# A change to a kernel

A Trainium2 kernel in Tile. Each change is traced through the code before it is run; then its result is given, and at the end why.

## The inputs

From the reference program:

~~~python
D_MODEL = 2048
BATCH = 1
SEQ = 256
DEPTH = 1
CHUNK = 64
Q_BLOCK = 128
ROPE_THETA = 500000.0
EPS = 1e-6
NEG_INF = -1e30
N_BRANCHES = 2
MLA_HEADS = 8
MLA_NOPE = 128
MLA_ROPE = 64
MLA_V = 128
MLA_Q_RANK = 512
MLA_KV_RANK = 256
DSA_HEADS = 8
DSA_KV_HEADS = 2
DSA_GROUP = DSA_HEADS // DSA_KV_HEADS
DSA_HEAD_DIM = 128
DSA_ROT = DSA_HEAD_DIM // 4
IDX_HEADS = 16
IDX_DIM = 64
IDX_ROT = IDX_DIM // 4
DSA_TOPK_MAX = 256
PEER_HEADS = 8
PEER_N_KEYS = 128
PEER_N_EXPERTS = PEER_N_KEYS * PEER_N_KEYS
PEER_KEY_DIM = 128
PEER_TOPK = 16
PEER_TOKEN_BLOCK = 128
IN_SIZES = (
    MLA_Q_RANK,
    MLA_KV_RANK,
    MLA_ROPE,
    DSA_HEADS * DSA_HEAD_DIM,
    DSA_KV_HEADS * DSA_HEAD_DIM,
    DSA_KV_HEADS * DSA_HEAD_DIM,
    IDX_HEADS * IDX_DIM,
    IDX_DIM,
    IDX_HEADS,
    N_BRANCHES * D_MODEL,
)
IN_WIDTH = sum(IN_SIZES)
D_MIX = D_MODEL
MLSTM_WIDTH = D_MIX // 2
MLSTM_HEADS = 4
MLSTM_HEAD_DIM = MLSTM_WIDTH // MLSTM_HEADS
MLSTM_CHUNK = 128
CONV_WIDTH = 4
def setup_inputs(seed=0):
    out = dict(first_inputs(seed))
    for name, value in second_inputs(seed + 1).items():
        if name != "x":
            out[name + "_2"] = value
    return out
def setup_inputs(seed=0):
    import zlib
    import numpy as np
    out = dict(_drawn_inputs(seed))
    spreads = {}
    factors = {}
    for name, (base, spread) in spreads.items():
        noise = np.random.default_rng([zlib.crc32(name.encode()), seed]).standard_normal(out[name].shape)
        drawn = base * np.exp(spread * noise) if base else spread * noise
        out[name] = __import__('jax').numpy.asarray(drawn.astype(out[name].dtype))
    for name, factor in factors.items():
        out[name] = (out[name] * factor).astype(out[name].dtype)
    return out
~~~

## The kernel

This version passes the check below. Parts that the changes do not touch are left out, as marked.

~~~python
from contextlib import ExitStack
import numpy as np
import concourse.bass as bass
import concourse.tile as tile
from concourse import mybir
dt = mybir.dt
F32, F32R, F16, U32, I32 = dt.float32, dt.float32r, dt.float16, dt.uint32, dt.int32
AF = mybir.ActivationFunctionType
OP = mybir.AluOpType
AX = mybir.AxisListType
P = 128
T = 256
TB = 2
D = 2048
KD = D // P
EPS = 1e-6
LOW = -3.0e38
SOON = 800
class Ctx:
    def __init__(self, ctx, tc):
        self.tc, self.nc = tc, tc.nc
        nc = self.nc
        pool = lambda name, bufs, **kw: ctx.enter_context(tc.tile_pool(name=name, bufs=bufs, **kw))
        self.const = pool("const", 1)
        self.state = pool("state", 1)
        self.wp = pool("weights", 2)
        self.ps = pool("psum", 2, space=bass.MemoryType.PSUM)
        it = self.const.tile([P, P], F32, name="iota_f")
# ... lines 29 to 31 left out
        self.ident = self.const.tile([P, P], F32, name="ident")
        nc.vector.tensor_scalar(self.ident, it, 0.0, None, op0=OP.is_equal)
        self.iota = self.const.tile([P, P], F16, name="iota_h")
        nc.gpsimd.iota(self.iota, pattern=[[1, P]], base=0, channel_multiplier=0,
                       allow_small_or_imprecise_dtypes=True)
        self.half_pi = self.const.tile([P, 1], F32, name="half_pi")
        nc.vector.memset(self.half_pi, float(np.pi / 2))
        self.x = self.state.tile([P, TB, D], F32, name="x")
        self.sq = self.state.tile([P, TB, 4], F32, name="x_sq")
        self.sq2 = self.state.tile([P, TB, 4], F32, name="x_sq2")
        self.twice, self.first, self.normed, self.z = False, {}, {}, {}
        self.bg = []
        self.late = []
        self.credit = 0.0
        self.fine = 0
    def defer(self, fn):
        self.late.append(fn)
    def flush(self):
        late, self.late = self.late, []
        for fn in late:
            fn()
    def load_x(self, src):
        for c in range(4):
            for tb in range(TB):
                cc = slice(c * 512, (c + 1) * 512)
                self.nc.sync.dma_start(self.x[:, tb, cc], src[tb * P:(tb + 1) * P, cc])
                self.square(self.x[:, tb, cc], self.sq[:, tb, c:c + 1])
    def square(self, src, dst):
        junk = self.ps.tile([P, 512], F32, name="ps_u", bufs=2)
        self.nc.scalar.activation(junk, src, AF.Square, accum_out=dst)
    def add_x(self, tb, c, ps, last=True):
        xx = self.x[:, tb, c * 512:(c + 1) * 512]
        self.nc.vector.tensor_tensor(xx, xx, ps, op=OP.add)
        if last:
            self.square(xx, self.sq[:, tb, c:c + 1])
    def sum_sq(self, tb, sq):
        ss = self.wp.tile([P, 1], F32, name="ss", bufs=4)
        self.nc.vector.tensor_reduce(ss, sq[:, tb], AX.X, OP.add)
        return ss
    def gained(self, tb, c, gb, zt):
        cc = slice(c * 512, (c + 1) * 512)
        o = self.x[:, tb, cc]
        if c < 2:
            self.nc.gpsimd.tensor_tensor(o, o, gb[:, cc], op=OP.mult)
            z = o
        else:
            z = zt[:, tb, (c - 2) * 512:(c - 1) * 512]
            self.z[tb, c] = z
            self.nc.vector.tensor_tensor(z, o, gb[:, cc], op=OP.mult)
            self.nc.gpsimd.tensor_tensor(o, o, gb[:, cc], op=OP.mult)
        self.square(z, self.sq2[:, tb, c:c + 1])
    def norm_steps(self, tb):
        v = self.nc.vector
        rs = self.wp.tile([P, 1], F32, name="rs_r", bufs=3)
        ss = self.sum_sq(tb, self.sq)
        yield
        if self.twice:
            s2 = self.sum_sq(tb, self.sq2)
            e = self.wp.tile([P, 1], F32, name="rs_e", bufs=2)
            v.tensor_scalar(e, ss, EPS / D, EPS * EPS, op0=OP.mult, op1=OP.add)
            yield from self.rsqrt_steps(rs, s2, 1.0 / D, e)
            self.first[tb] = ss
        else:
            yield from self.rsqrt_steps(rs, ss, 1.0 / D)
        n = self.wp.tile([P, D], F32, name="normed", tag="big", bufs=2)
        for c in range(4):
            cc = slice(c * 512, (c + 1) * 512)
            v.tensor_scalar(n[:, cc], self.z.pop((tb, c), self.x[:, tb, cc]), rs, None, op0=OP.mult)
            yield
        self.normed[tb] = n
    def norm_begin(self, tb):
        for _ in self.norm_steps(tb):
            pass
    def step(self, n):
        self.credit = min(self.credit, 0.0) + n
        idle = 0
        while self.credit > 0 and idle < len(self.bg):
            lane = self.bg.pop(0)
            try:
                took = next(lane)
            except StopIteration:
                continue
            self.bg.append(lane)
            self.credit -= took
            idle = 0 if took else idle + 1
    def lane(self):
        chain = []
        def run():
            while True:
                while not chain:
                    yield 0
                x = chain.pop(0)
                if x is None:
                    return
                yield from x
        self.bg.append(run())
        return chain
    def drain(self):
        while self.bg:
            self.credit = 0.0
            self.step(1)
    def weights(self, src, n=D, pool=0):
        nc = self.nc
        raw = self.wp.tile([P, D], F32, name="w_raw", bufs=2)
        nc.sync.dma_start(raw[:, :n], src)
        hi = self.wp.tile([P, D], F32R, name="w_hi", bufs=2)
        lo = self.wp.tile([P, D], F32R, name="w_lo", bufs=2)
        m = n - pool
        parts = 2 if self.fine > 0 else 1
        self.fine -= 1
        for i in range(parts):
            a, b = n * i // parts, n * (i + 1) // parts
            nc.scalar.copy(hi[:, a:b], raw[:, a:b])
        if pool:
            nc.gpsimd.tensor_tensor(lo[:, m:n], raw[:, m:n], hi[:, m:n].bitcast(F32), op=OP.subtract)
        for i in range(parts):
            a, b = m * i // parts, m * (i + 1) // parts
            nc.vector.tensor_tensor(lo[:, a:b], raw[:, a:b], hi[:, a:b].bitcast(F32), op=OP.subtract)
        return hi, lo
    def products(self, items, left, half=None):
        def mm(out, w, h, start, stop):
            a, b = (w, h) if left else (h, w)
            self.nc.tensor.matmul(out, lhsT=a, rhs=b, start=start, stop=stop)
        for i, (out, w, h, start, stop) in enumerate(items):
            mm(out, w[0], h[0], start, False)
            mm(out, w[0], h[1], False, False)
            if half and 4 * i >= 3 * len(items):
                half()
                half = None
        for out, w, h, start, stop in items:
            mm(out, w[1], h[0], False, stop)
    def row_products(self, ps, wh, wl, hh, hl, ks, n, tbs=range(TB), first=0, last=KD - 1, half=None):
        cut = lambda p, j: p[:, j * n:(j + 1) * n]
        tt = lambda tb: slice(tb * P, (tb + 1) * P)
        self.products([(ps[tb], (cut(wh, j), cut(wl, j)), (hh[:, k, tt(tb)], hl[:, k, tt(tb)]), k == first, k == last)
                       for j, k in enumerate(ks) for tb in tbs], False, half)
    def split(self, hi, lo, src):
        self.nc.scalar.copy(hi, src)
        self.nc.vector.tensor_tensor(lo, src, hi.bitcast(F32), op=OP.subtract)
    def rstd(self, src, n, name):
        nc = self.nc
        junk = self.wp.tile([P, D], F32, name="junk", tag="big", bufs=2)
        ss = self.wp.tile([P, 1], F32, name=name, tag="rs", bufs=2)
        nc.scalar.activation(junk[:, :n], src, AF.Square, accum_out=ss)
        return self.rsqrt(ss, 1.0 / n)
    def rsqrt_steps(self, out, ss, scale, eps=EPS):
        v = self.nc.vector
        m, q = (self.wp.tile([P, 1], F32, name=nm, bufs=3) for nm in ("rs_m", "rs_q"))
        v.tensor_scalar(m, ss, scale, eps, op0=OP.mult, op1=OP.add)
        yield
        v.tensor_scalar(q.bitcast(I32), m.bitcast(I32), 1, None, op0=OP.logical_shift_right)
# ... lines 183 to 186 left out
        for _ in range(3):
# ... lines 188 to 191 left out
    def rsqrt(self, ss, scale):
        r = self.wp.tile([P, 1], F32, name="rs_r", bufs=3)
        for _ in self.rsqrt_steps(r, ss, scale):
            pass
        return r
    def hT(self):
        return (self.state.tile([P, KD, T], F32R, name="hT_hi"),
                self.state.tile([P, KD, T], F32R, name="hT_lo"))
    def norm_T(self, g):
        with self.tc.high_priority(SOON):
            return self.norm_T_now(g)
    def norm_T_now(self, g):
        nc = self.nc
        gt = self.wp.tile([P, KD], F32, name="gain_col", bufs=1)
        nc.gpsimd.dma_start(gt, g)
        hh, hl = self.hT()
        def turn(tb):
            n = self.normed.pop(tb)
            tt = slice(tb * P, (tb + 1) * P)
            for c in range(4):
                ps = self.ps.tile([P, 4, P], F32, name="ps_v", bufs=4)
                for j in range(4):
                    nc.tensor.transpose(ps[:, j], n[:, (4 * c + j) * P:(4 * c + j + 1) * P], self.ident)
                for j in range(4):
                    k = 4 * c + j
# ... lines 217 to 220 left out
        for tb in range(TB):
# ... lines 222 to 226 left out
            def scale():
                for tb in range(TB):
                    r = self.rsqrt(self.first[tb], 1.0 / D)
                    for c in range(4):
                        o = self.x[:, tb, c * 512:(c + 1) * 512]
                        nc.vector.tensor_scalar(o, o, r, None, op0=OP.mult)
                        yield 0.4
# ... lines 234 to 236 left out
SEL = 16
QP = 768
UP = 768
UN = 14
S0 = 2.8
G0 = 6
NH = 8
HK = NH * SEL
GS = 2.0 ** 15
def peer(K, g, wq, keys, u, v, g_out, dst=None, later=None):
    nc, ctx = K.nc, ExitStack()
    nq = wq.shape[0]
    split_heads = nq == NH
    rp = ctx.enter_context(K.tc.tile_pool(name="route", bufs=1))
    kt = rp.tile([P, keys.shape[1], P], F32, name="keysT", tag="acts", bufs=4)
    nc.gpsimd.dma_start(kt, keys)
    hh, hl = K.norm_T(g)
    i1T = rp.tile([P, T], F32, name="i1T")
    i2T = rp.tile([P, T], F16, name="i2T")
    gh = rp.tile([P, T], F16, name="g_hi")
    gl = rp.tile([P, T], F16, name="g_lo")
    iota16 = rp.tile([P, SEL], F32, name="iota16")
    nc.vector.tensor_copy(iota16, K.iota[:, :SEL])
    vals = rp.tile([P, TB, 2 * NH, SEL], F32, name="vals")
    idx = rp.tile([P, TB, 2 * NH, SEL], U32, name="idx")
    def top16(vals, idx, s):
        nc.vector.max(vals[:, 0:8], s)
        nc.vector.max_index(idx[:, 0:8], vals[:, 0:8], s)
        nc.vector.match_replace(s, vals[:, 0:8], s, LOW)
        nc.vector.max(vals[:, 8:16], s)
        nc.vector.max_index(idx[:, 8:16], vals[:, 8:16], s)
    def first_tops(S, hp):
        for tb in range(TB):
            top16(vals[:, tb, hp], idx[:, tb, hp], S[:, tb])
            yield 1.0
    def cols(ps, w):
        K.products([(ps, [p[:, k * P:(k + 1) * P] for p in w], (hh[:, k], hl[:, k]), k == 0, k == KD - 1)
                    for k in range(KD)], True)
    chain = K.lane()
    def scores(q, qt):
        halves = 2 if split_heads else 1
        sp = [K.ps.tile([P, TB, P], F32, name="ps_g", bufs=2) for _ in range(halves)]
        for tb in range(TB):
            tt = slice(tb * P, (tb + 1) * P)
            if split_heads:
                for h in range(2):
                    nc.tensor.matmul(sp[h][:, tb], lhsT=qt[h * 64:(h + 1) * 64, tt],
                                     rhs=kt[h * 64:(h + 1) * 64, q], start=True, stop=True)
            else:
                nc.tensor.matmul(sp[0][:, tb], lhsT=qt[:, tt], rhs=kt[:, q % 2], start=True, stop=True)
        for h in range(halves):
            S = rp.tile([P, TB, P], F32, name="scores", bufs=2)
            nc.scalar.copy(S, sp[h])
            chain.append(first_tops(S, halves * q + h))
    last = None
    for q in range(nq):
        w = K.weights(wq[q], pool=QP)
        ps = K.ps.tile([P, T], F32, name="ps_u", bufs=2)
        cols(ps, w)
        qt = rp.tile([P, T], F32, name="qT", bufs=2)
        nc.scalar.copy(qt, ps)
        if last:
            scores(*last)
        last = (q, qt)
        K.step(3.0 if split_heads else 2.0)
    ready = [False] * TB
    RECTS = ((0, 1, 16), (1, 3, 8), (4, 4, 4), (8, 8, 2))
    NC = sum(n * m for _, n, m in RECTS)
    def routing(tb):
        v3, i3 = vals[:, tb], idx[:, tb]
        idf = i3.bitcast(F32)
        nc.vector.tensor_copy(idf, i3)
        v4 = v3.rearrange("p (h two) k -> p h two k", two=2)
        i4 = idf.rearrange("p (h two) k -> p h two k", two=2)
        cand = K.wp.tile([P, NH, NC], F32, name="cand", tag="big", bufs=2)
        o = 0
        for a0, n, m in RECTS:
            B = [P, NH, n, m]
# ... lines 315 to 319 left out
        tv = rp.tile([P, NH, SEL], F32, name="tv")
        ti = rp.tile([P, NH, SEL], U32, name="ti")
# ... lines 322 to 324 left out
        new = lambda name, d=F32: rp.tile([P, NH, SEL], d, name=name)
# ... lines 326 to 345 left out
        sm = rp.tile([P, NH], F32, name="sm")
        v.tensor_reduce(sm, dif, AX.X, OP.add)
        v.reciprocal(sm, sm)
        G = dif
# ... lines 350 to 352 left out
        for half, pf in enumerate((p_, m1)):
            oh = K.wp.tile([P, NH, SEL, SEL], F32, name="oh", tag="big", bufs=2)
# ... lines 355 to 361 left out
        idx2 = rp.tile([P, 2, HK], F32, name="idx2")
# ... lines 363 to 365 left out
        ps = K.ps.tile([P, 4, P], F32, name="ps_g", bufs=2)
# ... lines 367 to 376 left out
    NJ = 64
    TG = 8
    st = {}
    def gates(r, on_pool):
        def prepare(t0):
            oh1 = K.wp.tile([P, TG, P], F16, name="oh1", tag="two_a", bufs=2)
# ... lines 383 to 385 left out
            oh2 = rp.tile([P, TG, NJ], F16, name="oh2", bufs=2)
# ... lines 387 to 389 left out
            rh = rp.tile([P, TG, NJ], F16, name="rh", bufs=2)
            rl = rp.tile([P, TG, NJ], F16, name="rl", bufs=2)
            nc.vector.tensor_tensor(rh, oh2, b2(gh), op=OP.mult)
            nc.vector.tensor_tensor(rl, oh2, b2(gl), op=OP.mult)
            return oh1, rh, rl
        def use(t0, oh1, rh, rl):
            ps = K.ps.tile([P, TG, NJ], F32, name="ps_g", bufs=2)
            for t in range(TG):
                nc.tensor.matmul(ps[:, t], lhsT=oh1[:, t], rhs=rh[:, t], start=True, stop=False)
                nc.tensor.matmul(ps[:, t], lhsT=oh1[:, t], rhs=rl[:, t], start=False, stop=True)
            for q in range(4):
                nd = min(max(st["done"] - 16 * q, 0), 16)
                src = lambda a, b: ps[:, :, 16 * q + a:16 * q + b].rearrange("p t j -> p j t")
                dst = lambda a, b: st["A"][q][:, a:b, t0:t0 + TG]
                if nd:
                    nc.vector.scalar_tensor_tensor(dst(0, nd), src(0, nd), 1.0 / GS, dst(0, nd),
                                                   op0=OP.mult, op1=OP.mult)
                if nd < 16:
                    nc.scalar.activation(dst(nd, 16), src(nd, 16), AF.Copy, scale=1.0 / GS)
            st["groups"] = t0 // TG + 1
        last = None
        for t0 in range(0, T, TG):
            while not ready[t0 // P]:
                if last:
                    use(*last)
                    last = None
                yield 0
            new = prepare(t0)
            yield 1.8 + 0.17 * (TG - on_pool)
            if last:
                use(*last)
                yield 0.9
            last = (t0,) + new
        use(*last)
        yield 0.9
    scores(*last)
    chain += [routing(0), routing(1), None]
    for r in range(2):
        st.update(done=0, groups=0, A=[rp.tile([P, 16, T], F32, name="acts", tag="acts", bufs=4) for _ in range(4)])
        K.bg.append(gates(r, 8 if r else G0))
        for jp in range(NJ // 2):
            if r == 0 and st["groups"] == T // TG and later is not None:
                K.bg.append(later)
                later = None
            ps = K.ps.tile([P, 2, T], F32, name="ps_u", bufs=2)
            for jj in range(2):
                if jp == NJ // 2 - 1 and jj:
                    K.fine = 3
                w = K.weights(u[r * NJ + jp * 2 + jj], pool=UP if r == 0 and jp < UN else 0)
                cols(ps[:, jj], w)
                K.step(1.5 if r else S0)
            a = st["A"][jp // 8][:, (2 * jp) % 16:(2 * jp) % 16 + 2]
            tg = st["groups"] * TG
            if tg:
                tmp = K.wp.tile([P, 2, T], F32, name="act_tmp", tag="two_b", bufs=2)
# ... lines 445 to 449 left out
        while st["groups"] < T // TG:
            K.credit = 0.0
            K.step(1)
        if later is not None:
            K.bg.append(later)
            later = None
        end, zt = r == 1, None
        if end:
            gb = K.wp.tile([P, D], F32, name="gain", tag="big", bufs=2)
            nc.gpsimd.dma_start(gb, bass.AP(tensor=g_out.tensor, offset=g_out.offset, ap=[[0, P], [1, D]]))
        for dh in range(2):
            acc = [[K.ps.tile([P, 512], F32, name="ps_v", bufs=4) for _ in range(2)] for _ in range(TB)]
            def tile_v(jp):
                wh, wl = K.weights(v[dh, r * NJ // 2 + jp])
                a = st["A"][jp // 8][:, (2 * jp) % 16:(2 * jp) % 16 + 2]
                ch = K.wp.tile([P, 2, T], F32R, name="coef_hi", tag="two_a", bufs=2)
                cl = K.wp.tile([P, 2, T], F32R, name="coef_lo", tag="two_b", bufs=2)
                K.split(ch, cl, a)
                def mm(tbs, cs):
                    at = lambda jj, c: slice(jj * 1024 + c * 512, jj * 1024 + (c + 1) * 512)
                    tt = lambda tb: slice(tb * P, (tb + 1) * P)
                    K.products([(acc[tb][c], (wh[:, at(jj, c)], wl[:, at(jj, c)]), (ch[:, jj, tt(tb)], cl[:, jj, tt(tb)]),
                                 jp == 0 and jj == 0, jp == NJ // 2 - 1 and jj == 1)
                                for jj in range(2) for tb in tbs for c in cs], False)
                return mm
            def add(tb, c):
                C = 2 * dh + c
                K.add_x(tb, C, acc[tb][c], end)
                if end and dst is None:
                    K.gained(tb, C, gb, zt)
                elif end and dh == 0:
                    o = K.x[:, tb, C * 512:(C + 1) * 512]
                    nc.gpsimd.tensor_tensor(o, o, gb[:, C * 512:(C + 1) * 512], op=OP.mult)
# ... lines 483 to 486 left out
            if pair:
                K.fine = 4
                if dst is None:
                    K.twice = True
                    zt = rp.tile([P, TB, 1024], F32, name="gained", tag="acts", bufs=4)
# ... lines 492 to 513 left out
NEG = -1.0e30
TWO_PI_SCALES = (2.0 ** 22, 2.0 ** 11, 1.0)
ROUND = 1.5 * 2.0 ** 23
def two_pi_parts(scale, n=4):
# ... lines 518 to 520 left out
    for _ in range(n):
# ... lines 522 to 526 left out
        p = Fraction(int(rest * Fraction(2) ** -e)) * Fraction(2) ** e
        parts.append(float(p))
        rest -= p
    return parts
def reduce_angle(K, r, n, scales=TWO_PI_SCALES):
    nc = K.nc
    for s in scales:
        nc.vector.tensor_scalar(n, r, 1.0 / (2.0 * np.pi * s), ROUND, op0=OP.mult, op1=OP.add)
        nc.vector.tensor_scalar(n, n, ROUND, None, op0=OP.subtract)
        for c in two_pi_parts(s):
            nc.vector.scalar_tensor_tensor(r, n, -c, r, op0=OP.mult, op1=OP.add)
        yield 2
    nc.vector.tensor_scalar(r, r, 3.1415925, -3.1415925, op0=OP.min, op1=OP.max)
def mix1(K, I):
    nc, tc, ctx = K.nc, K.tc, ExitStack()
    mp = ctx.enter_context(tc.tile_pool(name="mix1", bufs=1))
    wt = lambda shape, name, bufs=2, dtype=F32, tag=None: mp.tile(shape, dtype, name=name, tag=tag or name, bufs=bufs)
    b8 = lambda shape, name, dtype=F32: mp.tile(shape, dtype, name=name, tag="b8", bufs=5)
    ps_g = lambda shape: K.ps.tile(shape, F32, name="ps_g", bufs=2)
    ps_u = lambda shape: K.ps.tile(shape, F32, name="ps_u", bufs=2)
    ps_v = lambda shape: K.ps.tile(shape, F32, name="ps_v", bufs=4)
    perm = wt([P, 3, P], "perm", 1)
    nc.gpsimd.dma_start(perm, I["rope_perm"])
    NF = 33
    inv = wt([NF, 1], "inv", 1)
    nc.gpsimd.dma_start(inv, I["rope_inv"])
    posi = K.wp.tile([NF, T], I32, name="posi", tag="two_a", bufs=2)
    pap = I["positions"]
    nc.gpsimd.dma_start(posi, bass.AP(tensor=pap.tensor, offset=pap.offset, ap=[[0, NF], [1, T]]))
    gq = K.wp.tile([P, 512], F32, name="gq", tag="two_b", bufs=2)
    nc.gpsimd.dma_start(gq, bass.AP(tensor=I["mla_q_norm_g"].tensor, offset=I["mla_q_norm_g"].offset, ap=[[0, P], [1, 512]]))
    gkv = K.wp.tile([P, 256], F32, name="gkv", tag="two_b", bufs=2)
    nc.gpsimd.dma_start(gkv, bass.AP(tensor=I["mla_kv_norm_g"].tensor, offset=I["mla_kv_norm_g"].offset, ap=[[0, P], [1, 256]]))
    mask = wt([P, TB, T], "mask", 1)
    nc.vector.memset(mask, 0.0)
    nc.vector.memset(mask[0:64, 0, 64:P], NEG)
    nc.vector.memset(mask[0:64, 1, 192:T], NEG)
    hh, hl = K.norm_T(I["norm_mix_g"])
    fsel = K.wp.tile([NF, 3, P], F32, name="rope_sel", tag="big", bufs=2)
    nc.gpsimd.dma_start(fsel, I["rope_sel"])
    cosF = wt([P, 3, T], "cosF", 1)
    sinF = wt([P, 3, T], "sinF", 1)
    def tables():
        buf = K.wp.tile([NF, 4, T], F32, name="angles", tag="big", bufs=2)
        r, n, c, s = (buf[:, k] for k in range(4))
        nc.vector.tensor_copy(r, posi)
        nc.vector.tensor_scalar(r, r, inv, None, op0=OP.mult)
# ... lines 574 to 578 left out
        for kind in range(3):
            ps = ps_g([P, 2, T])
            for k, src in enumerate((c, s)):
                nc.tensor.matmul(ps[:, k], lhsT=fsel[:, kind], rhs=src, start=True, stop=True)
            nc.scalar.copy(cosF[:, kind], ps[:, 0])
            nc.scalar.copy(sinF[:, kind], ps[:, 1])
            yield 1
    def rows(src, n, kg, step=2):
        ps = [ps_v([P, 512]) for _ in range(TB)]
        for i in range(KD // kg):
            wh, wl = K.weights(src[i], kg * n)
            K.row_products([p[:, :n] for p in ps], wh, wl, hh, hl, range(i * kg, (i + 1) * kg), n)
            if i == 1:
                K.flush()
            K.step(step)
        return ps
    def cols(out, w, off, nk, bh, bl):
        K.products([(out, [p[:, off + k * P:off + (k + 1) * P] for p in w], (bh[:, k], bl[:, k]), k == 0, k == nk - 1)
                    for k in range(nk)], True)
    def norm_rows(ps, n, g, dst):
        nk = n // P
        nms = []
        for tb in range(TB):
            r = K.rstd(ps[tb][:, :n], n, "rs")
            nm = K.wp.tile([P, 512], F32, name="normed", tag="two_a", bufs=2)[:, :n]
            nc.vector.scalar_tensor_tensor(nm, ps[tb][:, :n], r, g, op0=OP.mult, op1=OP.mult)
            nms.append(nm)
        def rest():
            for tb, nm in enumerate(nms):
                pt = ps_g([P, 4, P])
                for i in range(nk):
                    nc.tensor.transpose(pt[:, i], nm[:, i * P:(i + 1) * P], K.ident)
                K.split(dst[:, 0, :, tb * P:(tb + 1) * P], dst[:, 1, :, tb * P:(tb + 1) * P], pt[:, :nk])
        K.defer(rest)
    def rope(dst, ps, kind, then=None):
        raw = K.wp.tile([P, T], F32, name="rope_raw", tag="two_a", bufs=2)
        nc.scalar.copy(raw, ps)
        def rest():
            pp = ps_g([P, T])
            nc.tensor.matmul(pp, lhsT=perm[:, kind], rhs=raw, start=True, stop=True)
            m = wt([P, T], "rope_m", 3, tag="one")
            nc.vector.tensor_tensor(m, pp, sinF[:, kind], op=OP.mult)
            nc.gpsimd.tensor_tensor(raw, raw, cosF[:, kind], op=OP.mult)
            nc.vector.tensor_tensor(dst, raw, m, op=OP.add)
            if then:
                then()
        K.defer(rest)
    K.bg.append(tables())
    cqT = b8([P, 2, 4, T], "cqT", F32R)
    ckvT = wt([P, 2, 2, T], "ckvT", 1, F32R, tag="four")
    dv = wt([P, TB, T], "dv", 1)
    iw = wt([P, TB, 16], "iw", 1)
    norm_rows(rows(I["in_cq"], 512, 4), 512, gq, cqT)
    ps = rows(I["in_kv"], 272, 4, 3)
    norm_rows(ps, 256, gkv, ckvT)
    for tb in range(TB):
        nc.scalar.activation(iw[:, tb], ps[tb][:, 256:272], AF.Copy, scale=0.25)
    ps = rows(I["in_dv"], 256, 8)
    for tb in range(TB):
# ... lines 638 to 644 left out
    def in_t(i):
        w = K.weights(I["in_t"][i])
        ps = ps_u([P, T])
        cols(ps, w, 0, KD, hh, hl)
        K.flush()
        return ps
    def pads(dst, ps, kind):
        tmp = K.wp.tile([P, T], F32, name="pad_tmp", tag="two_a", bufs=2)
        def then():
            nc.scalar.copy(dst[0:64, 0], tmp[0:64])
            nc.scalar.copy(dst[64:P, 1], tmp[64:P])
        rope(tmp, ps, kind, then)
    pads(kpe, in_t(0), 0)
    qn = b8([P, 8, T], "q_nope")
    qp = K.wp.tile([P, 4, T], F32, name="q_pe", tag="big", bufs=2)
# ... lines 660 to 672 left out
        ps = ps_u([P, T])
# ... lines 674 to 678 left out
    for tb in range(TB):
# ... lines 680 to 685 left out
    def attention(dst, scores, V, scale, bias):
        for hp in range(4):
            pT = wt([P, 2, TB, T], "probsT", 1, tag="four")
            for tb in range(TB):
                n = (tb + 1) * P
                S = ps_v([P, 2, T])
# ... lines 692 to 694 left out
                e = K.wp.tile([P, 2, T], F32, name="probs", tag="two_b", bufs=2)
# ... lines 696 to 729 left out
    def mla_scores(S, h, tb, n):
        tt = slice(tb * P, (tb + 1) * P)
        nc.tensor.matmul(S, lhsT=qn[:, h, tt], rhs=kn[:, h, :n], start=True, stop=False)
        nc.tensor.matmul(S, lhsT=qp[:, h // 2, tt], rhs=kpe[:, h % 2, :n], start=False, stop=True)
# ... lines 734 to 739 left out
    iq = K.wp.tile([P, 8, T], F32, name="iq", tag="big", bufs=2)
# ... lines 741 to 748 left out
        for tb in range(TB):
# ... lines 750 to 775 left out
    def dsa_scores(S, h, tb, n):
        nc.tensor.matmul(S, lhsT=dq[:, h, tb * P:(tb + 1) * P], rhs=dkT[:, h // 4, :n], start=True, stop=True)
# ... lines 778 to 781 left out
    mg = wt([P, KD, T], "merged", 1)
    def gate(i, dst):
        w = K.weights(I["in_gates"][i])
        ps = ps_u([P, T])
        cols(ps, w, 0, KD, hh, hl)
        nc.scalar.activation(dst, ps, AF.Sigmoid)
# ... lines 788 to 792 left out
    for src in (oa, ob):
# ... lines 794 to 800 left out
        ps = ps_v([P, 2, T])
# ... lines 802 to 812 left out
def out_proj(K, src, hh, hl, order=(0, 1, 2, 3), per=1, ready=None):
    for c0 in range(0, 4, per):
        ps = [[K.ps.tile([P, 512], F32, name="ps_v", bufs=4) for _ in range(TB)] for _ in range(per)]
        def tile_o(c, i):
            wh, wl = K.weights(src[(c0 + c) * 4 + i])
            def mm(*tbs):
                K.row_products(ps[c], wh, wl, hh, hl, range(4 * i, 4 * i + 4), 512, tbs, 4 * order[0], 4 * order[-1] + 3)
                if i == order[-1]:
                    with K.tc.high_priority(SOON if c0 + per == 4 else 0):
                        for tb in tbs:
                            K.add_x(tb, c0 + c, ps[c][tb])
            return mm
# ... lines 825 to 834 left out
        for tb in range(TB):
# ... lines 836 to 840 left out
NB = 32
MH = 4
# ... lines 843 to 857 left out
def s5_prepare(K, I, dram):
    nc, v = K.nc, K.nc.vector
    prm = K.wp.tile([P, 64, NB], F32, name="s5_prm", tag="big", bufs=2)
    slot = iter(range(64))
# ... lines 862 to 897 left out
    Z = K.wp.tile([P, 2, NB, 32], F32, name="s5_z", tag="big", bufs=2)
# ... lines 899 to 914 left out
    for _ in range(4):
        yield 1.5
    for i in range(4):
        ps = K.ps.tile([P, 2, 2, P], F32, name="ps_g", bufs=2)
# ... lines 919 to 940 left out
    base = K.wp.tile([P, 2, NB, 2, 16], F32, name="s5_base", tag="big", bufs=2)
# ... lines 942 to 944 left out
    for k in range(4):
        n = 2 ** k
        B = [P, NB, 2, n]
# ... lines 948 to 955 left out
    buf = K.wp.tile([P, 4, 2, T], F32, name="s5_tab", tag="big", bufs=2)
    g = nc.gpsimd
    for b in range(NB):
        tab = buf[:, b % 2]
        tm = buf[:, 2:4].rearrange("p m c (i j) -> p m c i j", i=16)
        B = [P, 2, 16, 16]
# ... lines 962 to 968 left out
def s5_dram(K, ctx):
    dp = ctx.enter_context(K.tc.tile_pool(name="s5_dram", bufs=1, space=bass.MemoryType.DRAM))
    return dict(bt=dp.tile([P, D], F32, name="s5_bt"), mag=dp.tile([P, NB], F32, name="s5_mag"),
                tab=dp.tile([NB, P, 2 * T], F32, name="s5_rot"))
def mix2(K, I, dram):
    nc, tc, ctx = K.nc, K.tc, ExitStack()
    v, act, pe, g = nc.vector, nc.scalar, nc.tensor, nc.gpsimd
    mp = ctx.enter_context(tc.tile_pool(name="mix2", bufs=1))
    wt = lambda shape, name, bufs=1, dtype=F32, tag=None: mp.tile(shape, dtype, name=name, tag=tag or name, bufs=bufs)
    ps_g = lambda shape: K.ps.tile(shape, F32, name="ps_g", bufs=2)
    ps_u = lambda shape: K.ps.tile(shape, F32, name="ps_u", bufs=2)
    ps_v = lambda shape: K.ps.tile(shape, F32, name="ps_v", bufs=4)
    hh, hl = K.norm_T(I["norm1_g"])
    def load(shape, name, src, tag=None):
        t = wt(shape, name, tag=tag) if tag != "big" else K.wp.tile(shape, F32, name=name, tag="big", bufs=2)
        nc.gpsimd.dma_start(t, src)
        return t
# ... lines 986 to 995 left out
    v.tensor_scalar(maskT, K.diff, 0.0, NEG, op0=OP.is_lt, op1=OP.mult)
    def in_cols(src):
        w = K.weights(src, pool=512)
        ps = ps_u([P, T])
        items = [(ps, [p[:, k * P:(k + 1) * P] for p in w], (hh[:, k], hl[:, k]), k == 0, k == KD - 1) for k in range(KD)]
        K.products(items, True, lambda: K.step(1.4))
        return ps
    uT = wt([P, 8, T], "uT")
# ... lines 1004 to 1006 left out
    def s5_in(b):
# ... lines 1008 to 1019 left out
        X[b] = xt = K.wp.tile([P, 2, T], F32, name="s5_xt", tag="two_a", bufs=2)
        v.tensor_tensor(xt[:, 0], m1[:, 0], m2[:, 1], op=OP.add)
        v.tensor_tensor(xt[:, 1], m2[:, 0], m1[:, 1], op=OP.subtract)
    def s5_scan(b):
        xt = X.pop(b)
        cb, sb = rots.pop(b)
        mb = mag[:, b:b + 1].to_broadcast([P, T])
        st = wt([P, 2, T], "m1", 2)
        for part in range(2):
            v.tensor_tensor_scan(st[:, part], mb, xt[:, part], 0.0, op0=OP.mult, op1=OP.add)
        m3 = wt([P, 2, T], "m2", 2)
        m4 = K.wp.tile([P, 2, T], F32, name="s5_m4", tag="two_a", bufs=2)
        g.tensor_tensor(m3, st, cb, op=OP.mult)
        v.tensor_tensor(m4, st, sb, op=OP.mult)
        S[b] = m3, m4
    def s5_out(b):
        i, q = divmod(b, 4)
        rows = slice(32 * q, 32 * q + 32)
        m3, m4 = S.pop(b)
        s = K.wp.tile([P, 2, T], F32, name="s5_s", tag="two_b", bufs=2)
        g.tensor_tensor(s[:, 0], m3[:, 0], m4[:, 1], op=OP.add)
        g.tensor_tensor(s[:, 1], m3[:, 1], m4[:, 0], op=OP.subtract)
        if q == 0:
            Y[i] = ps_v([P, T])
        return lambda: s5_y(b, s)
    def s5_y(b, s):
        i, q = divmod(b, 4)
        rows = slice(32 * q, 32 * q + 32)
        for part in range(2):
            pe.matmul(Y[i][rows], lhsT=ct[:, b, part], rhs=s[:, part], start=part == 0, stop=part == 1,
                      tile_position=(0, 32 * q))
        if q < 3:
            return None
        yy = wt([P, T], "s5y", 2)
        v.scalar_tensor_tensor(yy, uT[:, i], dd[:, i:i + 1], Y.pop(i), op0=OP.mult, op1=OP.add)
        act.activation(yy, yy, AF.Gelu)
        return lambda: s5_glu(i, yy)
    def s5_glu(i, yy):
        ab = ps_g([P, 2, T])
        for part in range(2):
            pe.matmul(ab[:, part], lhsT=glu[:, i, part], rhs=yy, start=True, stop=True)
        sg = wt([P, T], "s5sg", 2)
        act.activation(sg, ab[:, 1], AF.Sigmoid)
        v.tensor_tensor(ys[:, i], sg, ab[:, 0], op=OP.mult)
        have["ys"] = i + 1
    def s5():
        todo = []
        def due(n):
            for f in [f for m, f in todo if m <= n]:
                g = f()
                if g:
                    todo.append((n + 1, g))
            todo[:] = [(m, f) for m, f in todo if m > n]
        for n in range(NB + 2):
            while n < NB and n // 4 >= have["u"]:
                yield 0
            due(n)
            if n < NB:
                s5_in(n)
            if 1 <= n <= NB:
                s5_scan(n - 1)
            if n >= 2:
                todo.append((n + 2, s5_out(n - 2)))
            yield 2.4
        n = NB + 2
        while todo:
            due(n)
            n += 1
            yield 0.5
    K.bg.append(s5())
    for i in range(8):
        act.copy(uT[:, i], in_cols(I["in2_u"][i]))
        have["u"] = i + 1
        K.step(1.4)
    va = wt([P, TB, MH, 257], "v_aug")
    v.memset(va[:, :, :, 256:257], 1.0)
    gate = wt([P, TB, 8], "gate")
    sel = wt([4, MH, P], "sel")
    v.tensor_copy(sel, K.ident[0:4, 0:4, None].to_broadcast([4, MH, P]))
    R = {}
    for c in range(3):
        ps = [ps_u([P, 512]) for _ in range(TB)]
        for i in range(4):
            wh, wl = K.weights(I["in2_v"][c * 4 + i], 4 * 344, pool=344)
            K.row_products([p[:, :344] for p in ps], wh, wl, hh, hl, range(4 * i, 4 * i + 4), 344, half=lambda: K.step(1.4))
            K.step(1.4)
        for tb in range(TB):
            a = c * 344
            while a < min((c + 1) * 344, 1024):
                h, o = divmod(a, 256)
                n = min(256 - o, (c + 1) * 344 - a)
                act.copy(va[:, tb, h, o:o + n], ps[tb][:, a - c * 344:a - c * 344 + n])
                a += n
            if c == 2:
                v.tensor_tensor(gate[:, tb], ps[tb][:, 336:344], bgt, op=OP.add)
    def gates():
        row = lambda name: wt([4, T], name)
        li, x, e, t, b, m = (row("row_" + n) for n in ("li", "x", "e", "t", "b", "m"))
        it = wt([4, T], "row_i", dtype=I32)
        ps = ps_g([4, 2, T])
        for tb in range(TB):
            for k in range(2):
                pe.transpose(ps[:, k, tb * P:(tb + 1) * P], gate[:, tb, 4 * k:4 * k + 4], K.ident)
        act.copy(li, ps[:, 0])
        act.copy(x, ps[:, 1])
        v.scalar_tensor_tensor(e, x, -1.0, x, op0=OP.mult, op1=OP.max)
        v.tensor_scalar(e, e, -1.0, None, op0=OP.mult)
# ... lines 1127 to 1155 left out
        wl = wt([4, P], "wl")
# ... lines 1157 to 1159 left out
        for tb in range(TB):
# ... lines 1161 to 1170 left out
    qT, kT = wt([P, 8, T], "qT"), wt([P, 8, T], "kT")
    so = wt([P, 8, T], "so")
    def conv(dst, ps, i):
        y = wt([P, T], "conv_y", 2, tag="s5y")
        act.activation(y, ps, AF.Copy, scale=cw[:, i, 3:4])
        for j in range(3):
            n = 3 - j
            v.scalar_tensor_tensor(y[:, n:], ps[:, :T - n], cw[:, i, j:j + 1], y[:, n:], op0=OP.mult, op1=OP.add)
        act.activation(dst, y, AF.Silu)
    def head(h):
# ... lines 1181 to 1192 left out
        W = wt([P, 2, P], "W", 2, tag="m2")
# ... lines 1194 to 1209 left out
        for c in range(2):
# ... lines 1211 to 1228 left out
            for i in range(2):
                pe.transpose(pt[:, i], hn[:, i * P:(i + 1) * P], K.ident)
            for i in range(2):
                o = so[:, 2 * h + i, c * P:(c + 1) * P]
                v.scalar_tensor_tensor(o, pt[:, i], ng[:, 2 * h + i:2 * h + i + 1], o, op0=OP.mult, op1=OP.mult)
            yield 1
    ready = dict(h=0)
    def heads():
        for h in range(MH):
            while ready["h"] <= h:
                yield 0
            yield from head(h)
    K.bg.append(heads())
    for i in range(8):
        act.activation(so[:, i], in_cols(I["in2_o"][i]), AF.Sigmoid)
        K.step(1.4)
    for h in range(MH):
        for i in range(4):
            dst = (qT if i < 2 else kT)[:, 2 * h + i % 2]
            conv(dst, in_cols(I["in2_qk"][4 * h + i]), 4 * h + i)
            K.step(1.4)
        ready["h"] = h + 1
    ch, cl = K.hT()
    def before(i):
        while i >= 2 and have["ys"] < 4 * (i - 1):
            K.credit = 0.0
            K.step(1)
        if i == 1:
            K.drain()
        src, k = (ys, 8) if i >= 2 else (so, 0)
        K.split(ch[:, 4 * i:4 * i + 4], cl[:, 4 * i:4 * i + 4], src[:, 4 * i - k:4 * i - k + 4])
    out_proj(K, I["w_out_2"], ch, cl, (2, 3, 0, 1), 2, before)
    ctx.close()
def _ws(w):
    d, c = w.shape
    return np.ascontiguousarray(w.reshape(d // 128, 128, c // 128, 128).transpose(2, 1, 0, 3)).reshape(c // 128, 128, d)
def _rows(w, kg):
    d, n = w.shape
    return np.ascontiguousarray(w.reshape(d // (128 * kg), kg, 128, n).transpose(0, 2, 1, 3)).reshape(-1, 128, kg * n)
def _chunks(w, n, kg):
    return np.concatenate([_rows(w[:, i:i + n], kg) for i in range(0, w.shape[1], n)])
def rope_constants():
    inv = np.zeros((33, 1), np.float32)
    inv[:32, 0] = 500000.0 ** (-(np.arange(32) * 2.0) / 64)
    perm = np.zeros((128, 3, 128), np.float32)
    sel = np.zeros((33, 3, 128), np.float32)
    for kind, (block, rot) in enumerate(((64, 64), (128, 32), (64, 16))):
        half = rot // 2
        for p in range(128):
            i = p % block
            if i >= rot:
                sel[32, kind, p] = 1.0
                continue
            sel[(i % half) * (32 // half), kind, p] = 1.0
            if i < half:
                perm[p + half, kind, p] = -1.0
            else:
                perm[p - half, kind, p] = 1.0
    return perm, inv, sel
def layout1(a):
    o = {}
    w = np.asarray(a["w_in"])[0]
    cut = lambda s, n: w[:, s:s + n]
    o["in_cq"] = _rows(cut(0, 512), 4)
    o["in_kv"] = _rows(np.concatenate([cut(512, 256), cut(3456, 16)], 1), 4)
    o["in_dv"] = _rows(cut(2112, 256), 8)
    o["in_t"] = _ws(np.concatenate([cut(768, 64), cut(768, 64), cut(3392, 64), cut(3392, 64), cut(2368, 1024),
                                    cut(1856, 256), cut(832, 1024)], 1))
    o["in_gates"] = _ws(cut(3472, 4096))
    uq = np.asarray(a["mla_w_uq"])[0]
    uq = np.concatenate([uq[:, :, :128].reshape(512, 1024), uq[:, :, 128:].reshape(512, 512)], 1)
    o["uq"] = np.ascontiguousarray(_ws(uq).reshape(3, 4, 128, 512).transpose(0, 2, 1, 3)).reshape(3, 128, 2048)
    uk = np.asarray(a["mla_w_uk"])[0].reshape(256, 1024)
    o["uk"] = np.ascontiguousarray(_ws(uk).transpose(1, 0, 2)).reshape(128, 2048)
    o["uv"] = _rows(np.asarray(a["mla_w_uv"])[0].reshape(256, 1024), 2)[0]
    wa, wb = _ws(np.asarray(a["w_branch_a"])[0]), _ws(np.asarray(a["w_branch_b"])[0])
    o["w_ab"] = np.concatenate([wa, wb], 2)
    o["w_out"] = _chunks(np.asarray(a["w_out"])[0], 512, 4)
    for n in ("mla_q_norm_g", "mla_kv_norm_g"):
        o[n] = np.ascontiguousarray(np.asarray(a[n])[0])
    o["positions"] = np.ascontiguousarray(np.asarray(a["positions"]))
    o["rope_perm"], o["rope_inv"], o["rope_sel"] = rope_constants()
    return o
def layout2(a):
    o = {}
    get = lambda n: np.asarray(a[n])[0]
    w = get("w_in_2")
    q, k, v, og, gt, u = (w[:, s:e] for s, e in ((0, 1024), (1024, 2048), (2048, 3072), (3072, 4096), (4096, 4104), (4104, 5128)))
    o["in2_u"] = _ws(u)
    o["in2_v"] = _chunks(np.concatenate([v, gt], 1), 344, 4)
    o["in2_o"] = _ws(og)
    order = lambda x, y: np.concatenate([c for h in range(4) for c in (x[:, 256 * h:256 * h + 256], y[:, 256 * h:256 * h + 256])], 1)
    o["in2_qk"] = _ws(order(q, k))
    cw = get("conv_qk_w_2")
    o["conv_w"] = np.ascontiguousarray(order(cw[:, :1024], cw[:, 1024:]).reshape(4, 16, 128).transpose(2, 1, 0))
    o["b_gates"] = np.ascontiguousarray(get("b_gates_2"))
    o["mlstm_norm_g"] = np.ascontiguousarray(get("mlstm_norm_g_2").reshape(8, 128).T)
    st = lambda x: x.reshape(32, 128).T
    o["s5_lam"] = np.ascontiguousarray(np.stack([st(get("s5_lambda_re_2")), st(get("s5_lambda_im_2")),
                                                 st(np.repeat(get("s5_log_dt_2")[:, None], 64, 1))], 1))
    sb = lambda x: x.reshape(32, 128, 16).transpose(1, 0, 2).reshape(128, 512)
    o["s5_b"] = np.ascontiguousarray(np.concatenate([sb(get("s5_b_re_2")), sb(get("s5_b_im_2"))], 1))
    c = np.zeros((2, 64, 32, 2, 2, 16), np.float32)
    for part, n in enumerate(("s5_c_re_2", "s5_c_im_2")):
        x = get(n).reshape(32, 2, 16, 64)
        for g in range(2):
            c[g, :, :, part, g, :] = x[:, g].transpose(2, 0, 1)
    o["s5_c"] = c.reshape(128, 32, 2, 32)
    o["s5_d"] = np.ascontiguousarray(get("s5_d_2").reshape(8, 128).T)
    x = get("s5_glu_w_2").reshape(8, 8, 16, 2, 16)
    gl = np.zeros((8, 16, 8, 2, 8, 16), np.float32)
    for g in range(8):
        gl[g, :, :, :, g, :] = x[:, g].transpose(1, 0, 2, 3)
    o["s5_glu"] = gl.reshape(128, 8, 2, 128)
    o["w_out_2"] = _chunks(get("w_out_2"), 512, 4)
    return o
def layout_peer(wq, keys, u, v):
    wq = np.asarray(wq)[0].reshape(2048, -1)
    k = np.asarray(keys)[0]
    if k.ndim == 4:
        k = np.ascontiguousarray(k.transpose(1, 3, 0, 2)).reshape(128, 8, 128)
    else:
        k = np.ascontiguousarray(k.transpose(2, 0, 1))
    u = np.ascontiguousarray(np.asarray(u)[0].reshape(128, 128, 16, 128).transpose(1, 3, 2, 0)).reshape(128, 128, 2048)
    v = np.ascontiguousarray(np.asarray(v)[0].reshape(128, 64, 2, 2, 1024).transpose(3, 1, 0, 2, 4)).reshape(2, 64, 128, 2048)
    return _ws(wq), k, u, v
def layout(a):
    o = layout1(a)
    o.update(layout2(a))
    o["x"] = np.ascontiguousarray(np.asarray(a["x"])[0])
    o["p1_q"], o["p1_k"], o["p1_u"], o["p1_v"] = layout_peer(a["peer_w_q"], a["peer_sub_keys"], a["peer_u"], a["peer_v"])
    o["p2_q"], o["p2_k"], o["p2_u"], o["p2_v"] = layout_peer(a["peer_wq_2"], a["peer_subkeys_2"], a["peer_u_2"], a["peer_v_2"])
    for n, m in (("norm_mix_g", "norm_mix_g"), ("norm_ffn_g", "norm_ffn_g"), ("norm1_g", "norm1_g_2"), ("norm2_g", "norm2_g_2")):
        o[n] = np.ascontiguousarray(np.asarray(a[m])[0].reshape(16, 128).T)
    o["norm_final_g"] = np.ascontiguousarray(np.asarray(a["norm_final_g"]))
    o["final_g"] = np.ascontiguousarray(np.asarray(a["final_g_2"]))
    return o
def program(tc, I, out):
    with ExitStack() as ctx:
        K = Ctx(ctx, tc)
        K.load_x(I["x"])
        dram = s5_dram(K, ctx)
        mix1(K, I)
        peer(K, I["norm_ffn_g"], I["p1_q"], I["p1_k"], I["p1_u"], I["p1_v"], I["norm_final_g"],
             later=s5_prepare(K, I, dram))
        mix2(K, I, dram)
        peer(K, I["norm2_g"], I["p2_q"], I["p2_k"], I["p2_u"], I["p2_v"], I["final_g"], dst=out)
def kernel(**inputs):
    import concourse.bacc as bacc
    from concourse.bass_utils import run_bass_kernel_spmd
    arrays = layout(inputs)
    nc = bacc.Bacc("TRN2", target_bir_lowering=False, num_devices=1)
    I = {n: nc.dram_tensor("in_" + n, a.shape, dt.from_np(a.dtype), kind="ExternalInput").ap() for n, a in arrays.items()}
    out = nc.dram_tensor("out", (T, D), F32, kind="ExternalOutput").ap()
    with tile.TileContext(nc) as tc:
        program(tc, I, out)
    r = run_bass_kernel_spmd(nc, [{"in_" + n: a for n, a in arrays.items()}], core_ids=[0])
    return r.results[0]["out"].reshape(1, T, D)
~~~

## The check

Each version is built for the chip and then run in the instruction-level simulator with its race detector on. The run must end, and the outputs must be finite and agree with the reference within bounds. A version can fail by a data race, a semaphore race, a deadlock, NaN or inf, wrong values, a read of memory that it has not written, or a refusal by the build. The simulator fills memory that was never written with NaN and refuses most reads of bytes that still belong to an earlier tile. Tile gives a tile its slot at its first write; tiles of one tag take their slots in the order in which the code first writes them, while other ready work may be reordered; a deadlock over slots is found when the kernel is built.

## Change 1, to the kernel above

~~~diff
--- before.py
+++ after.py
@@ -50,12 +50,11 @@
         late, self.late = self.late, []
         for fn in late:
             fn()
-    def load_x(self, src):
+    def load_x(self, src, tb):
         for c in range(4):
-            for tb in range(TB):
-                cc = slice(c * 512, (c + 1) * 512)
-                self.nc.sync.dma_start(self.x[:, tb, cc], src[tb * P:(tb + 1) * P, cc])
-                self.square(self.x[:, tb, cc], self.sq[:, tb, c:c + 1])
+            cc = slice(c * 512, (c + 1) * 512)
+            self.nc.sync.dma_start(self.x[:, tb, cc], src[tb * P:(tb + 1) * P, cc])
+            self.square(self.x[:, tb, cc], self.sq[:, tb, c:c + 1])
     def square(self, src, dst):
         junk = self.ps.tile([P, 512], F32, name="ps_u", bufs=2)
         self.nc.scalar.activation(junk, src, AF.Square, accum_out=dst)
@@ -165,12 +164,28 @@
         tt = lambda tb: slice(tb * P, (tb + 1) * P)
         self.products([(ps[tb], (cut(wh, j), cut(wl, j)), (hh[:, k, tt(tb)], hl[:, k, tt(tb)]), k == first, k == last)
                        for j, k in enumerate(ks) for tb in tbs], False, half)
+    def lead_products(self, ps, tiles, hh, hl, kg, n):
+        for tb in range(TB):
+            for i, (wh, wl) in enumerate(tiles):
+                self.row_products(ps, wh, wl, hh, hl, range(i * kg, (i + 1) * kg), n, (tb,))
+    def lead_cols(self, src, hh, hl, dst):
+        tiles = [self.weights(src[i]) for i in range(2)]
+        ps = [self.ps.tile([P, T], F32, name="ps_u", bufs=2) for _ in range(TB)]
+        self.lead_products(ps, tiles, hh, hl, 8, T)
+        pt = self.ps.tile([P, 2, T], F32, name="ps_g", bufs=2)
+        for tb in range(TB):
+            r = self.wp.tile([P, T], F32, name="lead", tag="two_a", bufs=2)
+            self.nc.scalar.copy(r, ps[tb])
+            for i in range(2):
+                self.nc.tensor.transpose(pt[:, i, tb * P:(tb + 1) * P], r[:, i * P:(i + 1) * P], self.ident)
+        for i in range(2):
+            dst(i, pt[:, i])
     def split(self, hi, lo, src):
         self.nc.scalar.copy(hi, src)
         self.nc.vector.tensor_tensor(lo, src, hi.bitcast(F32), op=OP.subtract)
     def rstd(self, src, n, name):
         nc = self.nc
-        junk = self.wp.tile([P, D], F32, name="junk", tag="big", bufs=2)
+        junk = self.ps.tile([P, 512], F32, name="ps_u", bufs=2)
         ss = self.wp.tile([P, 1], F32, name=name, tag="rs", bufs=2)
         nc.scalar.activation(junk[:, :n], src, AF.Square, accum_out=ss)
         return self.rsqrt(ss, 1.0 / n)
@@ -288,16 +303,17 @@
             S = rp.tile([P, TB, P], F32, name="scores", bufs=2)
             nc.scalar.copy(S, sp[h])
             chain.append(first_tops(S, halves * q + h))
-    last = None
-    for q in range(nq):
+    def query(q, ps):
+        qt = rp.tile([P, T], F32, name="qT", bufs=2)
+        nc.scalar.copy(qt, ps)
+        scores(q, qt)
+    K.lead_cols(wq, hh, hl, query)
+    K.step(3.0 if split_heads else 2.0)
+    for q in range(2, nq):
         w = K.weights(wq[q], pool=QP)
         ps = K.ps.tile([P, T], F32, name="ps_u", bufs=2)
         cols(ps, w)
-        qt = rp.tile([P, T], F32, name="qT", bufs=2)
-        nc.scalar.copy(qt, ps)
-        if last:
-            scores(*last)
-        last = (q, qt)
+        query(q, ps)
         K.step(3.0 if split_heads else 2.0)
     ready = [False] * TB
     RECTS = ((0, 1, 16), (1, 3, 8), (4, 4, 4), (8, 8, 2))
@@ -422,7 +438,6 @@
             last = (t0,) + new
         use(*last)
         yield 0.9
-    scores(*last)
     chain += [routing(0), routing(1), None]
     for r in range(2):
         st.update(done=0, groups=0, A=[rp.tile([P, 16, T], F32, name="acts", tag="acts", bufs=4) for _ in range(4)])
@@ -561,6 +576,11 @@
     nc.vector.memset(mask, 0.0)
     nc.vector.memset(mask[0:64, 0, 64:P], NEG)
     nc.vector.memset(mask[0:64, 1, 192:T], NEG)
+    K.fine = 2
+    tiles = []
+    for tb in range(TB):
+        K.load_x(I["x"], tb)
+        tiles.append(K.weights(I["in_cq"][tb]))
     hh, hl = K.norm_T(I["norm_mix_g"])
     fsel = K.wp.tile([NF, 3, P], F32, name="rope_sel", tag="big", bufs=2)
     nc.gpsimd.dma_start(fsel, I["rope_sel"])
@@ -585,12 +605,15 @@
             yield 1
     def rows(src, n, kg, step=2):
         ps = [ps_v([P, 512]) for _ in range(TB)]
-        for i in range(KD // kg):
+        if tiles:
+            K.lead_products([p[:, :n] for p in ps], tiles, hh, hl, kg, n)
+        for i in range(len(tiles), KD // kg):
             wh, wl = K.weights(src[i], kg * n)
             K.row_products([p[:, :n] for p in ps], wh, wl, hh, hl, range(i * kg, (i + 1) * kg), n)
             if i == 1:
                 K.flush()
             K.step(step)
+        tiles.clear()
         return ps
     def cols(out, w, off, nk, bh, bl):
         K.products([(out, [p[:, off + k * P:off + (k + 1) * P] for p in w], (bh[:, k], bl[:, k]), k == 0, k == nk - 1)
@@ -1087,10 +1110,13 @@
             n += 1
             yield 0.5
     K.bg.append(s5())
-    for i in range(8):
-        act.copy(uT[:, i], in_cols(I["in2_u"][i]))
+    def u_in(i, ps):
+        act.copy(uT[:, i], ps)
         have["u"] = i + 1
         K.step(1.4)
+    K.lead_cols(I["in2_u"], hh, hl, u_in)
+    for i in range(2, 8):
+        u_in(i, in_cols(I["in2_u"][i]))
     va = wt([P, TB, MH, 257], "v_aug")
     v.memset(va[:, :, :, 256:257], 1.0)
     gate = wt([P, TB, 8], "gate")
@@ -1267,6 +1293,10 @@
     return np.ascontiguousarray(w.reshape(d // (128 * kg), kg, 128, n).transpose(0, 2, 1, 3)).reshape(-1, 128, kg * n)
 def _chunks(w, n, kg):
     return np.concatenate([_rows(w[:, i:i + n], kg) for i in range(0, w.shape[1], n)])
+def _lead(w):
+    o = _ws(w)
+    o[:2] = _rows(w[:, :256], 8)
+    return o
 def rope_constants():
     inv = np.zeros((33, 1), np.float32)
     inv[:32, 0] = 500000.0 ** (-(np.arange(32) * 2.0) / 64)
@@ -1314,7 +1344,7 @@
     get = lambda n: np.asarray(a[n])[0]
     w = get("w_in_2")
     q, k, v, og, gt, u = (w[:, s:e] for s, e in ((0, 1024), (1024, 2048), (2048, 3072), (3072, 4096), (4096, 4104), (4104, 5128)))
-    o["in2_u"] = _ws(u)
+    o["in2_u"] = _lead(u)
     o["in2_v"] = _chunks(np.concatenate([v, gt], 1), 344, 4)
     o["in2_o"] = _ws(og)
     order = lambda x, y: np.concatenate([c for h in range(4) for c in (x[:, 256 * h:256 * h + 256], y[:, 256 * h:256 * h + 256])], 1)
@@ -1351,7 +1381,7 @@
         k = np.ascontiguousarray(k.transpose(2, 0, 1))
     u = np.ascontiguousarray(np.asarray(u)[0].reshape(128, 128, 16, 128).transpose(1, 3, 2, 0)).reshape(128, 128, 2048)
     v = np.ascontiguousarray(np.asarray(v)[0].reshape(128, 64, 2, 2, 1024).transpose(3, 1, 0, 2, 4)).reshape(2, 64, 128, 2048)
-    return _ws(wq), k, u, v
+    return _lead(wq), k, u, v
 def layout(a):
     o = layout1(a)
     o.update(layout2(a))
@@ -1366,7 +1396,6 @@
 def program(tc, I, out):
     with ExitStack() as ctx:
         K = Ctx(ctx, tc)
-        K.load_x(I["x"])
         dram = s5_dram(K, ctx)
         mix1(K, I)
         peer(K, I["norm_ffn_g"], I["p1_q"], I["p1_k"], I["p1_u"], I["p1_v"], I["norm_final_g"],
~~~

### Trace

1. Hunks in order.
- `load_x(src, tb)`: one token block per call; touches `K.x`, `sq`, `ps_u` junk.
- New `lead_products`, `lead_cols`: tags `w_raw/w_hi/w_lo` (2 slots), `ps_u` (2), `ps_g` (2), `two_a` (2).
- `rstd`: junk moves from SBUF `big` to PSUM `ps_u` [P,512].
- `peer`: `query` calls `scores` at once; q=0,1 come from `lead_cols`; the trailing `scores(*last)` goes.
- `mix1`: x loads interleaved with two `in_cq` weight tiles; `K.fine = 2`; `rows` consumes `tiles`.
- `mix2`: `u_in`, with `lead_cols` for i=0,1.
- Host: `_lead` for `in2_u` and `wq`; `load_x` leaves `program`.

2. Is x written before it is read? `K.load_x(I["x"], tb)` runs for tb 0 and 1 before `K.norm_T(I["norm_mix_g"])`, covering c=0..3 and all of `sq`. `s5_dram` only declares DRAM tiles. Nothing printed reads x earlier.

3. Early weight tiles. `K.weights(I["in_cq"][tb])` with n=2048 equals `kg * n` = 4·512. With fine=2, tile 0 has parts=2 and tile 1 has parts=2, and fine ends at 0. Halves 0:1024 and 1024:2048 cover `hi` and `lo`. Both `w_hi` slots are then held until `lead_products`. The printed lines of `norm_T_now` take `gain_col`, `hT`, `ps_v`, `big`, `ss` and `rs_*`, and no weight tile. Lines 217-226 are left out. `tables` starts only at the first `K.step`, so no third weight tile is written before these two are read.

4. `rows(in_cq, 512, 4)` accumulation flags.
- tb0: tile 0 has k=0..3, with start at k==0 on the hi·hi product only. Tile 1 has k=4..7 with no start.
- tb1: the same in `ps[1]`, a separate bank.
- The loop runs i=2,3 with k=8..15, and stop falls at k==15 in the lo pass.
- `i == 1` never occurs in this call, so `K.flush()` is skipped. Does a deferred job wait on it? No `defer` precedes the first `rows`, so `late` is empty.
- `tiles.clear()` restores the full loop for `in_kv` and `in_dv`, where i==1 flushes as before.
- Two `K.step(2)` calls are lost, so `tables` advances 4 credits later.

5. Does the delay of `tables` close a slot cycle on `two_a`?
- `posi` holds slot A. Its one printed reader is `tensor_copy(r, posi)`, traced at the first step, now after i=2 and still before `norm_rows`. `nm` tb0 takes B and `nm` tb1 takes A after that copy.
- Remaining credit is 4 + 4·3 + 2·2 = 20 before line 638. `reduce_angle` yields 2 three times and the matmul loop yields 1 three times. Lines 574-578 and 638-644 are left out, so the total cost of `tables` cannot be formed. The printed part sums to 9, under 20.
- The first readers of `sinF` are in the deferred `rest` of `pads(kpe, …)`, later than all those steps.

6. `rstd` junk in `ps_u`.
- n is 512 or 256 in the printed calls, inside [P,512] fp32. That is one 2 KiB bank, the size the tag already has from `square`.
- The instruction reads a `ps_v` tile and writes a `ps_u` tile on ScalarE. The Trainium skill, "PSUM — Partial Sum Buffer", gives ScalarE PSUM reads and 4-byte PSUM writes; its limit of one PSUM tensor input concerns VectorE inputs.
- Slots: `norm_rows` runs between `rows` calls, which hold only `ps_v`. No `ps_u` tile is held open there.
- Any call from `head` would lie in lines left out. If there is one, the traced order puts it at most inside an `in_cols` holding one `ps_u` slot, which leaves the other free.
- Pressure on `big` only falls.

7. `_lead` layout.
- `_rows(w[:, :256], 8)` has shape (2,128,2048), matching `o[:2]`. Tile i holds row (8i+j)·128+p, columns 0..255, at j·256.
- `cut(wh, j)` with n=256 and ks=range(8i, 8i+8) matches this. Start is at k=0 and stop at k=15.
- `ps[tb]` is [tokens, 256 columns]. The transpose of `r[:, i*P:(i+1)*P]` puts columns i·128+p on partitions and tokens at tb·128. That equals the old `_ws` tile i product.
- Does `o[:2] = …` overwrite the source? The transpose in `_ws` is non-contiguous, so `ascontiguousarray` copies, and the right side reads the untouched `w`.

8. `pt` [P,2,256] fp32 is 2048 B, one bank, written by four single transposes into disjoint 128-column ranges. A start clears bits and leaves data, and nothing accumulates. All 512 columns are written before `dst` reads them.

9. `ps_g` slots in `peer`, where `pt` holds slot A.
- Not split: `query(0)` copies `pt[:,0]`, then `scores` takes one `sp`, slot B. `query(1)` copies `pt[:,1]` and releases A. Then `sp` takes A or B. No cycle forms.
- Split (`nq == NH`; the 4-D key branch with 8 key tiles serves it): `scores(0)` needs `sp[0]` and `sp[1]`. `sp[0]` takes B. `sp[1]` needs A or B.
- B is released by `nc.scalar.copy(S, sp[0])`. That copy needs both tb matmuls into `sp[0]`, so the order is h0/tb0, h1/tb0, h0/tb1 in the code. Nothing orders h0/tb1, which is not a first write, behind h1/tb0, so it may run ahead.
- A is released by the qt copy of `query(1)`. That copy needs only `pt` and the second `qT` slot, which is free (bufs=2). It is ready work independent of `sp[1]`.
- Either route frees a slot, so the squeeze resolves. Within one `sp[h]` all writes come from one row tile, and the two tiles stay in different banks or are ordered by the release.

10. `scores` slots (bufs=2) in the split case. `query(0)` writes S0 and S1, and `query(1)` writes S2 and S3, before any `K.step`.
- The readers of S0 are in `first_tops`, which is only appended to `chain` and is traced later.
- They depend on S0, `vals` and `idx` alone, so they are ready once S0 is written. S2's copy waits for them.
- Do they wait on anything behind S2? They use no slot of a rotating tag. The lane's trace may lag by several heads: 2 appends of cost 2 per q against a step of 3.0.
- The VectorE `lo` subtracts of later weights do not gate them, so no cycle is found. All chains are traced before `routing`, since `chain +=` appends after them.
- Head indices `halves*q+h` still cover 0..15.

11. `lead_cols` on `two_a` and `ps_u`.
- Two `r` tiles take both `two_a` slots and are released by the transposes that follow at once. Earlier holders are finished `pad_tmp`, `rope_raw` or `coef_hi` tiles, whose readers were traced before.
- In `mix2`, `s5()` first steps inside `u_in(0)`, after both `r` tiles, so `s5_xt` follows them.
- `u_in(0)` steps with `pt` live, so any `ps_g` use in `s5_in` (lines left out) has slot B. The copy of `pt[:,1]` into `uT[:,1]` depends on nothing from s5.
- `have["u"]` is set after each copy is traced.
- Both `ps_u` slots are taken after earlier junk squares, which have no readers.
- `r` is 1 KiB, below the tag's size, so no space grows.

12. Weighing. No fault that is certain on every schedule was found. Layouts, flags and first writes close in steps 2-4, 7 and 8. The riskiest new access is the first write of `sp[1]` while `pt` holds a `ps_g` slot, with S2 behind it. It is closed by `nc.scalar.copy(qt, ps)` of `query(1)`, which has its own `qT` slot and releases `pt`. A slot deadlock at build is the remaining risk. The forecast is a pass.

Verdict before the run: it passes the check (chance of passing: 66 in 100).

### Result

The version passed the check.

## Why change 1 passed

A near version deadlocked:

~~~text
DeadlockException: Deadlock detected!
Tile gain_col_21784 (needed by I-21785, InstDMACopy from kernel.py::221) is waiting for a slot of tag 'gain_col' (without tag= or offset=, a tile's tag is its name) of pool 'weights' (bufs=1); all of that tag's slots are held by gain_col_6297.
Tile junk_421 (needed by I-423, InstActivation from kernel.py::190) is waiting for a slot of tag 'big' of pool 'weights' (bufs=2); all of that tag's slots are held by angles_376, rope_sel_288.
[cut]
~~~

From that version to this one:

~~~diff
--- before.py
+++ after.py
@@ -186,5 +186,5 @@
     def rstd(self, src, n, name):
         nc = self.nc
-        junk = self.wp.tile([P, D], F32, name="junk", tag="big", bufs=2)
+        junk = self.ps.tile([P, 512], F32, name="ps_u", bufs=2)
         ss = self.wp.tile([P, 1], F32, name=name, tag="rs", bufs=2)
         nc.scalar.activation(junk[:, :n], src, AF.Square, accum_out=ss)
~~~

The tightest place is the tag `big` (`bufs=2`) in `mix1`. `fsel` (`rope_sel`) holds one slot and `buf` (`angles`) holds the other until the `fsel[:, kind]` matmuls of `tables`. The change starts `rows(I["in_cq"], 512, 4)` at `range(len(tiles), KD // kg)`, so only two `K.step(2)` calls run before the first `norm_rows`, 4 credits instead of 8. If the left-out lines of `tables` call `reduce_angle` with its three scales, 6 credits of yields come ahead of those matmuls. The message shows both tiles still live when `rstd` needs its junk tile. `junk = self.ps.tile([P, 512], F32, name="ps_u", bufs=2)` keeps `rstd` out of `big`.

The near version kept junk in `big`. Its message has `junk_421` waiting for `big`, with both slots held by `angles_376` and `rope_sel_288`. The deciding rule comes from that message: a third tile of a two-slot tag waits for a release, and a cycle through that wait stops the build.

The message is cut. The closing edge likely runs through `ps_g`. The `K.flush()` at `i == 1` of `rows(I["in_kv"], 272, 4, 3)` comes after 4 + 3 = 7 credits and writes the `pt` tiles of `norm_rows`, which need `rstd`. The later `ps_g([P, 2, T])` tiles of `tables` are first written behind them. The `gain_col` wait is likely downstream. In the original kernel 8 credits also fall short of the 9 counted for `tables`, so junk could wait there too. The 8 + 3 = 11 credits before that flush likely put every `ps_g` tile of `tables` ahead of `pt`, though part of `tables` is not printed. That deadlock gives no program. The simulator pass settles nothing about the chip.

The trace in hindsight. The forecast was right, but the trace missed what protects it. Step 5 saw the `tables` delay and tested `two_a` and `sinF`, not `big`, where `rope_sel` and `angles` stay live. Step 6 said only "Pressure on `big` only falls" and did not link the junk move to that delay. Step 12 ranked `sp[1]` riskiest instead.

The sums 4 + 12 + 4 = 20 and 6 + 3 = 9 recount, but the 6 assumes a call of `reduce_angle` that is not printed. Step 6's remark on `big` holds for the `rstd` hunk alone, since the delay keeps `rope_sel` and `angles` live longer. Step 11's list of earlier `two_a` holders omits `s5_xt` and `s5_m4`, which precede `lead_cols` in the second `peer`.

Steps 3, 5, 6 and 11 rested on left-out lines. Steps 9 and 10 guessed that Tile would reorder ready work. The pass settles the `ps_g`, `scores` and `ps_u` slot doubts for this build, without showing which release route was taken.

To carry over. When a change removes `K.step` calls ahead of a background generator, list every tag that generator holds open and count the foreground tiles of those tags first written before the generator's last readers are traced.
